# Ordering of the Pool engine's MoE routing setup in a hand-synchronised two-block transformer kernel

A Trainium2 kernel in raw Bass, reviewed for correctness before it was run.

## The reference

~~~python
import math
import jax, jax.numpy as jnp
from jax import lax
import numpy as np
D_MODEL = 1024
BATCH = 1
SEQ = 256
DEPTH = 2
CHUNK = 64
POOL_WIDTH = D_MODEL // 2
POOL_WINDOWS = (2, 4, 8, 16)
N_POOL_GROUPS = len(POOL_WINDOWS)
POOL_GROUP = POOL_WIDTH // N_POOL_GROUPS
SB_WIDTH = D_MODEL - POOL_WIDTH
SB_HEAD_DIM = 64
SB_HEADS = SB_WIDTH // SB_HEAD_DIM
Q_BLOCK = 128
IN_WIDTH = POOL_WIDTH + 3 * SB_WIDTH
D_FF = 2816
N_EXPERTS = 8
TOP_K = 2
EXPERT_FF = 2816
MOE_BLOCK = 256
N_DENSE = (DEPTH + 1) // 2
N_MOE = DEPTH // 2
DN_ALPHA = (2 * DEPTH) ** 0.25
DN_BETA = (8 * DEPTH) ** -0.25
LN_EPS = 1e-5
def layer_norm(x, g, b):
    xf = x.astype(jnp.float32)
    mu = jnp.mean(xf, axis=-1, keepdims=True)
    xc = xf - mu
    var = jnp.mean(xc * xc, axis=-1, keepdims=True)
    y = xc * lax.rsqrt(var + LN_EPS) * g.astype(jnp.float32) + b.astype(jnp.float32)
    return y.astype(x.dtype)
def pool_mixer(u, pool_w, pool_scale):
    B, S, _ = u.shape
    ug = u.astype(jnp.float32).reshape(B, S, N_POOL_GROUPS, POOL_GROUP)
    cs = jnp.cumsum(ug, axis=1)
    pos = jnp.arange(S)
    outs = []
    for gi, w in enumerate(POOL_WINDOWS):
        c = cs[:, :, gi]
        lagged = jnp.pad(c, ((0, 0), (w, 0), (0, 0)))[:, :S]
        cnt = jnp.minimum(pos + 1, w).astype(jnp.float32)[None, :, None]
        outs.append((c - lagged) / cnt - ug[:, :, gi])
    d = jnp.stack(outs, axis=2)
    y = jnp.einsum('bsgc,gcd->bsgd', d, pool_w.astype(jnp.float32))
    y = y.reshape(B, S, POOL_WIDTH) * pool_scale.astype(jnp.float32)
    return y.astype(u.dtype)
def stick_breaking_attention(q, k, v):
    S = q.shape[2]
    scale = 1.0 / math.sqrt(SB_HEAD_DIM)
    outs = []
    for blk in range(S // Q_BLOCK):
        start = blk * Q_BLOCK
        end = start + Q_BLOCK
        qb = q[:, :, start:end].astype(jnp.float32)
        kb = k[:, :, :end].astype(jnp.float32)
        vb = v[:, :, :end].astype(jnp.float32)
        z = jnp.einsum('bhtd,bhsd->bhts', qb, kb) * scale
        t_idx = start + jnp.arange(Q_BLOCK)[:, None]
        s_idx = jnp.arange(end)[None, :]
        mask = s_idx < t_idx
        log_1m_beta = jnp.where(mask, jax.nn.log_sigmoid(-z), 0.0)
        between = lax.cumsum(log_1m_beta, axis=3, reverse=True) - log_1m_beta
        att = jnp.where(mask, jnp.exp(jax.nn.log_sigmoid(z) + between), 0.0)
        outs.append(jnp.einsum('bhts,bhsd->bhtd', att, vb))
    return jnp.concatenate(outs, axis=2).astype(q.dtype)
def swiglu(x, wg, wu, wd):
    return (jax.nn.silu(x @ wg) * (x @ wu)) @ wd
def moe_ffn(x, router, wg, wu, wd):
    B, S, D = x.shape
    T = B * S
    A = T * TOP_K
    xf = x.reshape(T, D)
    logits = xf.astype(jnp.float32) @ router.astype(jnp.float32)
    top_logits, top_idx = lax.top_k(logits, TOP_K)
    gates = jax.nn.softmax(top_logits, axis=-1)
    flat_e = top_idx.reshape(-1)
    flat_tok = jnp.repeat(jnp.arange(T, dtype=jnp.int32), TOP_K)
    flat_g = gates.reshape(-1)
    order = jnp.argsort(flat_e)
    sorted_e = flat_e[order]
    counts = jnp.zeros((N_EXPERTS,), jnp.int32).at[flat_e].add(1)
    padded = ((counts + MOE_BLOCK - 1) // MOE_BLOCK) * MOE_BLOCK
    start = jnp.cumsum(counts) - counts
    pend = jnp.cumsum(padded)
    pstart = pend - padded
    rank = jnp.arange(A, dtype=jnp.int32) - start[sorted_e]
    dest = pstart[sorted_e] + rank
    n_slots = ((A + MOE_BLOCK - 1) // MOE_BLOCK) * MOE_BLOCK + N_EXPERTS * MOE_BLOCK
    n_blocks = n_slots // MOE_BLOCK
    slot_tok = jnp.zeros((n_slots,), jnp.int32).at[dest].set(flat_tok[order])
    slot_g = jnp.zeros((n_slots,), jnp.float32).at[dest].set(flat_g[order])
    block_e = jnp.minimum(
        jnp.searchsorted(pend, jnp.arange(n_blocks, dtype=jnp.int32) * MOE_BLOCK, side='right'),
        N_EXPERTS - 1)
    xs = xf[slot_tok].reshape(n_blocks, MOE_BLOCK, D)
    def expert_block(args):
        xb, e = args
        return swiglu(xb, wg[e], wu[e], wd[e])
    ys = lax.map(expert_block, (xs, block_e)).reshape(n_slots, D)
    out = jnp.zeros((T, D), jnp.float32).at[slot_tok].add(ys.astype(jnp.float32) * slot_g[:, None])
    return out.astype(x.dtype).reshape(B, S, D)
def first_inputs(seed: int = 0) -> dict:
    key = jax.random.key(seed)
    ks = jax.random.split(key, 24)
    f32 = jnp.float32
    nrm = lambda k, shape, s: jax.random.normal(k, shape, f32) * s
    x = jax.random.normal(ks[0], (BATCH, SEQ, D_MODEL), f32)
    ln_in_g = 1.0 + nrm(ks[1], (D_MODEL,), 0.02)
    ln_in_b = nrm(ks[2], (D_MODEL,), 0.02)
    w_in = nrm(ks[3], (DEPTH, D_MODEL, IN_WIDTH), D_MODEL ** -0.5)
    w_in = w_in.at[:, :, POOL_WIDTH + 2 * SB_WIDTH:].multiply(DN_BETA)
    pool_w = nrm(ks[4], (DEPTH, N_POOL_GROUPS, POOL_GROUP, POOL_GROUP), POOL_GROUP ** -0.5)
    pool_scale = 1.0 + nrm(ks[5], (DEPTH, POOL_WIDTH), 0.1)
    w_out = nrm(ks[6], (DEPTH, D_MODEL, D_MODEL), D_MODEL ** -0.5) * DN_BETA
    ln1_g = 1.0 + nrm(ks[7], (DEPTH, D_MODEL), 0.02)
    ln1_b = nrm(ks[8], (DEPTH, D_MODEL), 0.02)
    ffn_wg = nrm(ks[9], (N_DENSE, D_MODEL, D_FF), D_MODEL ** -0.5)
    ffn_wu = nrm(ks[10], (N_DENSE, D_MODEL, D_FF), D_MODEL ** -0.5)
    ffn_wd = nrm(ks[11], (N_DENSE, D_FF, D_MODEL), D_FF ** -0.5) * DN_BETA
    moe_router = nrm(ks[12], (N_MOE, D_MODEL, N_EXPERTS), D_MODEL ** -0.5)
    moe_wg = nrm(ks[13], (N_MOE, N_EXPERTS, D_MODEL, EXPERT_FF), D_MODEL ** -0.5)
    moe_wu = nrm(ks[14], (N_MOE, N_EXPERTS, D_MODEL, EXPERT_FF), D_MODEL ** -0.5)
    moe_wd = nrm(ks[15], (N_MOE, N_EXPERTS, EXPERT_FF, D_MODEL), EXPERT_FF ** -0.5) * DN_BETA
    ln2_g = 1.0 + nrm(ks[16], (DEPTH, D_MODEL), 0.02)
    ln2_b = nrm(ks[17], (DEPTH, D_MODEL), 0.02)
    return {"x": x, "ln_in_g": ln_in_g, "ln_in_b": ln_in_b, "w_in": w_in, "pool_w": pool_w,
            "pool_scale": pool_scale, "w_out": w_out, "ln1_g": ln1_g, "ln1_b": ln1_b,
            "ffn_wg": ffn_wg, "ffn_wu": ffn_wu, "ffn_wd": ffn_wd, "moe_router": moe_router,
            "moe_wg": moe_wg, "moe_wu": moe_wu, "moe_wd": moe_wd, "ln2_g": ln2_g, "ln2_b": ln2_b}
def first_block(x, ln_in_g, ln_in_b, w_in, pool_w, pool_scale, w_out, ln1_g, ln1_b,
              ffn_wg, ffn_wu, ffn_wd, moe_router, moe_wg, moe_wu, moe_wd, ln2_g, ln2_b):
    B, S, _ = x.shape
    h = layer_norm(x, ln_in_g, ln_in_b)
    for layer in range(DEPTH):
        proj = h @ w_in[layer]
        u_pool = proj[..., :POOL_WIDTH]
        qkv = proj[..., POOL_WIDTH:].reshape(B, S, 3, SB_HEADS, SB_HEAD_DIM)
        qkv = jnp.transpose(qkv, (2, 0, 3, 1, 4))
        y_pool = pool_mixer(u_pool, pool_w[layer], pool_scale[layer])
        y_sb = stick_breaking_attention(qkv[0], qkv[1], qkv[2])
        y_sb = jnp.transpose(y_sb, (0, 2, 1, 3)).reshape(B, S, SB_WIDTH)
        mix = jnp.concatenate([y_pool, y_sb], axis=-1) @ w_out[layer]
        h = layer_norm(DN_ALPHA * h + mix, ln1_g[layer], ln1_b[layer])
        if layer % 2 == 0:
            i = layer // 2
            f = swiglu(h, ffn_wg[i], ffn_wu[i], ffn_wd[i])
        else:
            i = layer // 2
            f = moe_ffn(h, moe_router[i], moe_wg[i], moe_wu[i], moe_wd[i])
        h = layer_norm(DN_ALPHA * h + f, ln2_g[layer], ln2_b[layer])
    return h
HG_HEADS = 4
HG_KDIM = 128
HG_VDIM = 128
HG_CHUNK = 64
ATT_GROUPS = ((128, 1), (512, 4), (2048, 16))
N_GROUPS = 3
ATT_HEADS = 4
ATT_DIM = 128
ROPE_THETA = 500000.0
ROPE_DIM = ATT_DIM // 4
D_FF_2 = 4 * D_MODEL
EPS = 1e-6
HG_QK_W = HG_HEADS * HG_KDIM
HG_V_W = HG_HEADS * HG_VDIM
ATT_W = ATT_HEADS * ATT_DIM
ATT_QKV_W = 3 * N_GROUPS * ATT_W
SPLITS = (HG_QK_W, HG_QK_W, HG_V_W, HG_V_W, ATT_QKV_W, D_MODEL, D_MODEL)
N_IN = HG_QK_W + HG_QK_W + HG_V_W + HG_V_W + ATT_QKV_W + D_MODEL + D_MODEL
def rms_norm(x, g):
    xf = x.astype(jnp.float32)
    y = xf * lax.rsqrt(jnp.mean(xf * xf, axis=-1, keepdims=True) + EPS)
    return (y * g.astype(jnp.float32)).astype(x.dtype)
def partial_rope(t, cos, sin):
    tf = t.astype(jnp.float32)
    c = cos[:, None, :]
    s = sin[:, None, :]
    half = ROPE_DIM // 2
    r1 = tf[..., :half]
    r2 = tf[..., half:ROPE_DIM]
    out = jnp.concatenate([r1 * c - r2 * s, r2 * c + r1 * s, tf[..., ROPE_DIM:]], axis=-1)
    return out.astype(t.dtype)
def hgrn2_chunked(q, log_f, k, v):
    B, S, H, K = q.shape
    V = v.shape[-1]
    C = HG_CHUNK
    nc = S // C
    def chunks(t):
        return t.reshape(B, nc, C, H, t.shape[-1]).swapaxes(0, 1)
    causal = jnp.tril(jnp.ones((C, C), dtype=bool))[None, :, :, None, None]
    def step(state, xs):
        qc, gc, kc, vc = xs
        b = jnp.cumsum(gc, axis=1)
        rel = jnp.where(causal, b[:, :, None] - b[:, None, :], -jnp.inf)
        attn = jnp.einsum('bthk,btshk,bshk->bhts', qc, jnp.exp(rel), kc)
        o = (jnp.einsum('bhts,bshv->bthv', attn, vc)
             + jnp.einsum('bthk,bhkv->bthv', qc * jnp.exp(b), state))
        b_last = b[:, -1]
        k_dec = kc * jnp.exp(b_last[:, None] - b)
        state = state * jnp.exp(b_last)[..., None] + jnp.einsum('bshk,bshv->bhkv', k_dec, vc)
        return state, o
    state0 = jnp.zeros((B, H, K, V), jnp.float32)
    _, o = lax.scan(step, state0, (chunks(q), chunks(log_f), chunks(k), chunks(v)))
    return o.swapaxes(0, 1).reshape(B, S, H, V)
def dilated_window_attention(q, k, v, window, dilation):
    B, S, H, Dh = q.shape
    L = window // dilation
    period = dilation * L
    Sp = -(-S // period) * period
    M = Sp // dilation
    nb = M // L
    pad = Sp - S
    def to_blocks(t):
        t = jnp.pad(t, ((0, 0), (0, pad), (0, 0), (0, 0)))
        t = t.reshape(B, M, dilation, H, Dh)
        t = t.transpose(0, 2, 3, 1, 4)
        return t.reshape(B, dilation, H, nb, L, Dh)
    def with_prev(t):
        prev = jnp.pad(t, ((0, 0), (0, 0), (0, 0), (1, 0), (0, 0), (0, 0)))[:, :, :, :-1]
        return jnp.concatenate([prev, t], axis=4)
    qb = to_blocks(q).astype(jnp.float32)
    kw = with_prev(to_blocks(k)).astype(jnp.float32)
    vw = with_prev(to_blocks(v)).astype(jnp.float32)
    scores = jnp.einsum('bzhnqd,bzhnkd->bzhnqk', qb, kw) * (Dh ** -0.5)
    i = jnp.arange(L)[:, None]
    j = jnp.arange(2 * L)[None, :]
    delta = L + i - j
    band = (delta >= 0) & (delta <= L)
    n = jnp.arange(nb)[:, None, None]
    mask = band[None] & ((n > 0) | (j[None] >= L))
    scores = jnp.where(mask, scores, -jnp.inf)
    m = jnp.max(scores, axis=-1, keepdims=True)
    p = jnp.exp(scores - m)
    den = jnp.sum(p, axis=-1, keepdims=True)
    o = jnp.einsum('bzhnqk,bzhnkd->bzhnqd', p, vw) / den
    lse = (m + jnp.log(den))[..., 0]
    o = o.reshape(B, dilation, H, M, Dh).transpose(0, 3, 1, 2, 4).reshape(B, Sp, H, Dh)[:, :S]
    lse = lse.reshape(B, dilation, H, M).transpose(0, 3, 1, 2).reshape(B, Sp, H)[:, :S]
    return o, lse
def second_inputs(seed: int = 0) -> dict:
    key = jax.random.key(seed)
    ks = jax.random.split(key, 13)
    f32 = jnp.float32
    nrm = lambda k, shape, scale: jax.random.normal(k, shape, f32) * scale
    return {
        "x": nrm(ks[0], (BATCH, SEQ, D_MODEL), 1.0),
        "norm1_g": 1.0 + nrm(ks[1], (DEPTH, D_MODEL), 0.02),
        "w_in": nrm(ks[2], (DEPTH, D_MODEL, N_IN), D_MODEL ** -0.5),
        "hg_lower_bounds": nrm(ks[3], (DEPTH, HG_QK_W), 1.0),
        "hg_norm_g": 1.0 + nrm(ks[4], (DEPTH, HG_V_W), 0.02),
        "w_branch_a": nrm(ks[5], (DEPTH, HG_V_W, D_MODEL), HG_V_W ** -0.5),
        "w_branch_b": nrm(ks[6], (DEPTH, ATT_W, D_MODEL), ATT_W ** -0.5),
        "w_out": nrm(ks[7], (DEPTH, D_MODEL, D_MODEL), D_MODEL ** -0.5),
        "norm2_g": 1.0 + nrm(ks[8], (DEPTH, D_MODEL), 0.02),
        "w_up": nrm(ks[9], (DEPTH, D_MODEL, D_FF_2), D_MODEL ** -0.5),
        "w_down": nrm(ks[10], (DEPTH, D_FF_2, D_MODEL), D_FF_2 ** -0.5),
        "final_norm_g": 1.0 + nrm(ks[11], (D_MODEL,), 0.02),
    }
def second_block(x, norm1_g, w_in, hg_lower_bounds, hg_norm_g, w_branch_a, w_branch_b,
              w_out, norm2_g, w_up, w_down, final_norm_g):
    B, S, _ = x.shape
    f32 = jnp.float32
    split_idx = [int(c) for c in np.cumsum(SPLITS)[:-1]]
    pos = jnp.arange(S, dtype=f32)
    inv_freq = ROPE_THETA ** (-jnp.arange(0, ROPE_DIM, 2, dtype=f32) / ROPE_DIM)
    ang = pos[:, None] * inv_freq[None, :]
    cos, sin = jnp.cos(ang), jnp.sin(ang)
    lb_all = jnp.cumsum(jax.nn.softmax(hg_lower_bounds.astype(f32), axis=0), axis=0)
    lb_all = lb_all - lb_all[0:1]
    for l in range(DEPTH):
        h = rms_norm(x, norm1_g[l])
        z = h @ w_in[l]
        zq, zf, zi, zg, zatt, za, zb = jnp.split(z, split_idx, axis=-1)
        q_hg = jax.nn.silu(zq.astype(f32)).reshape(B, S, HG_HEADS, HG_KDIM)
        lb = lb_all[l]
        log_f = jnp.logaddexp(jnp.log(lb), jnp.log1p(-lb) + jax.nn.log_sigmoid(zf.astype(f32)))
        log_f = log_f.reshape(B, S, HG_HEADS, HG_KDIM)
        k_hg = -jnp.expm1(log_f)
        v_hg = zi.astype(f32).reshape(B, S, HG_HEADS, HG_VDIM)
        o_hg = hgrn2_chunked(q_hg, log_f, k_hg, v_hg)
        o_hg = rms_norm(o_hg, hg_norm_g[l].reshape(HG_HEADS, HG_VDIM))
        o_hg = o_hg * jax.nn.sigmoid(zg.astype(f32)).reshape(B, S, HG_HEADS, HG_VDIM)
        o_hg = o_hg.reshape(B, S, HG_V_W).astype(x.dtype)
        qkv = zatt.reshape(B, S, 3, N_GROUPS, ATT_HEADS, ATT_DIM)
        outs, lses = [], []
        for g, (window, dilation) in enumerate(ATT_GROUPS):
            qg = partial_rope(qkv[:, :, 0, g], cos, sin)
            kg = partial_rope(qkv[:, :, 1, g], cos, sin)
            vg = qkv[:, :, 2, g]
            o_g, lse_g = dilated_window_attention(qg, kg, vg, window, dilation)
            outs.append(o_g)
            lses.append(lse_g)
        w_grp = jax.nn.softmax(jnp.stack(lses, axis=0), axis=0)
        o_att = jnp.sum(w_grp[..., None] * jnp.stack(outs, axis=0), axis=0)
        o_att = o_att.reshape(B, S, ATT_W).astype(x.dtype)
        y = (jax.nn.sigmoid(za) * (o_hg @ w_branch_a[l])
             + jax.nn.sigmoid(zb) * (o_att @ w_branch_b[l]))
        x = x + y @ w_out[l]
        h2 = rms_norm(x, norm2_g[l])
        x = x + jnp.square(jax.nn.relu(h2 @ w_up[l])) @ w_down[l]
    return rms_norm(x, final_norm_g)
def setup_inputs(seed=0):
    out = dict(first_inputs(seed))
    for name, value in second_inputs(seed + 1).items():
        if name != "x":
            out[name + "_2"] = value
    return out
def reference(
    x, ln_in_g, ln_in_b, w_in, pool_w, pool_scale, w_out, ln1_g, ln1_b, ffn_wg, ffn_wu, ffn_wd,
    moe_router, moe_wg, moe_wu, moe_wd, ln2_g, ln2_b, norm1_g_2, w_in_2, hg_lower_bounds_2,
    hg_norm_g_2, w_branch_a_2, w_branch_b_2, w_out_2, norm2_g_2, w_up_2, w_down_2,
    final_norm_g_2,
):
    x = first_block(
        x, ln_in_g, ln_in_b, w_in, pool_w, pool_scale, w_out, ln1_g, ln1_b, ffn_wg, ffn_wu,
        ffn_wd, moe_router, moe_wg, moe_wu, moe_wd, ln2_g, ln2_b,
    )
    return second_block(
        x, norm1_g_2, w_in_2, hg_lower_bounds_2, hg_norm_g_2, w_branch_a_2, w_branch_b_2,
        w_out_2, norm2_g_2, w_up_2, w_down_2, final_norm_g_2,
    )
_drawn_inputs = setup_inputs
def setup_inputs(seed=0):
    import zlib
    import numpy as np
    out = dict(_drawn_inputs(seed))
    spreads = {}
    factors = {'norm1_g_2': 5.761, 'hg_lower_bounds_2': 3.783, 'hg_norm_g_2': 7.642}
    for name, (base, spread) in spreads.items():
        noise = np.random.default_rng([zlib.crc32(name.encode()), seed]).standard_normal(out[name].shape)
        drawn = base * np.exp(spread * noise) if base else spread * noise
        out[name] = __import__('jax').numpy.asarray(drawn.astype(out[name].dtype))
    for name, factor in factors.items():
        out[name] = (out[name] * factor).astype(out[name].dtype)
    return out
~~~

## The kernel before

This version failed with a data race:

~~~text
RaceCondition: Single-core race (core 0)
WRITE(mixer1_mag0) without proper synchronization with prior op WRITE(moe_total) which is Pool instruction #39, but this WRITE is only synchronized with Pool instructions through #32.
Prior Instruction I-4952 :  PL Memset out=[dt.float32@moe_total_set:[[2048, 128], [1, 2048]]] mode=Const constant=0  update:S[zeroed]++1
Current Instruction I-4516 : ACT Activation out=[dt.float32@mixer1_mag0_set+384:[[768, 128], [1, 384]]] in=[dt.float32@bank5_set:[[512, 128], [1, 384]], 0, 1, 0] func=ActivationFunctionType.Abs  update:S[own_act]++1
Prior Instruction Traceback:
  File 
~~~

Parts that the change does not touch are left out, as marked.

~~~python
from contextlib import ExitStack, contextmanager
import numpy as np
import concourse.bass as bass
from concourse import mybir
F32 = mybir.dt.float32
F32R = mybir.dt.float32r
I8 = mybir.dt.int8
I32 = mybir.dt.int32
ALU = mybir.AluOpType
ACT = mybir.ActivationFunctionType
AX = mybir.AxisListType.X
P = 128
D = 1024
S = 256
TT = S // P
KT = D // P
DEPTH = 2
ALPHA = (2 * DEPTH) ** 0.25
LN_EPS = 1e-5
RMS_EPS = 1e-6
POOL_W = 512
POOL_WINDOWS = (2, 4, 8, 16)
SB_HEADS = 8
SB_DIM = 64
FF = 2816
FT = FF // P
E = 8
SLOTS = 128
OVER = 3
HG_HEADS = 4
ATT_HEADS = 4
ATT_GROUPS = 3
DILATIONS = (1, 4, 16)
ROPE_DIM = 32
ROPE_THETA = 500000.0
# ... lines 36 to 38 left out
BIG = 30000.0
MASKED = -3.0e30
CHUNK = 2048
PIECE = CHUNK // 2
RAW = 5
PAIRS = 4
TAIL = 3
HG_LEVELS = (64, 32, 16, 8, 4, 2, 1)
MIXER_COLS = (("u", 0, 0), ("u", 1, 1), ("q", 0, 2), ("k", 0, 4), ("v", 0, 6), ("q", 1, 3), ("k", 1, 5), ("v", 1, 7))
LAYER_COLS = (2, 3, 0, 1, 4, 5, 6, 7) + tuple(range(8, 34))
N_MIXER = 2 * len(MIXER_COLS) + KT
N_FFN = 2 * FT + FT
N_EXPERT = 2 * FT + FT
N_LAYER = 2 * len(LAYER_COLS) + 8 + KT + NT2 + NT2
# ... lines 53 to 157 left out
AT_MIXER = (0, N_MIXER + N_FFN)
AT_FFN = N_MIXER
AT_MOE = 2 * N_MIXER + N_FFN
AT_LAYER = (AT_MOE + E * N_EXPERT, AT_MOE + E * N_EXPERT + N_LAYER)
N_PIECES = AT_LAYER[1] + N_LAYER
# ... lines 163 to 180 left out
class Chip:
    def __init__(self, nc, A, const_at, ctx):
# ... lines 183 to 195 left out
        self.banks = [ctx.enter_context(nc.psum_tensor(f"bank{i}", [P, 512], F32))[:, :] for i in range(8)]
# ... lines 197 to 203 left out
    def sb(self, name, n, dt=F32):
        return self.ctx.enter_context(self.nc.sbuf_tensor(name, [P, n], dt))[:, :]
    def sem(self, name):
        if name not in self.sems:
            self.sems[name] = self.ctx.enter_context(self.nc.semaphore(name))
# ... lines 209 to 226 left out
    def area(self, name):
        with ExitStack() as stack:
            def take(what, n, a=None, b=None, dt=F32):
                v = stack.enter_context(self.nc.sbuf_tensor(f"{name}_{what}", [P, n], dt))[:, :]
# ... lines 231 to 289 left out
def tensor_tail(k, x, tiles, first_bank, ready):
    T = k.nc.tensor
# ... lines 292 to 300 left out
def tensor_transposes(k, src, ready):
    T = k.nc.tensor
# ... lines 303 to 388 left out
def scalar_residual_norm(k, end):
# ... lines 390 to 392 left out
    scalar_layer_norm(k, 1)
def norm_ready(k, t):
    return k.sem("normed"), 2 * k.normed - 1 + t
def scalar_gains(k, g, b):
    k.nc.scalar.wait_ge(*norm_ready(k, 1))
    k.nc.scalar.dma_start(k.gains[:, 0, :], g.partition_broadcast(P)).then_inc(k.sem("loaded_gains"), 16)
    k.nc.scalar.dma_start(k.gains[:, 1, :], b.partition_broadcast(P)).then_inc(k.sem("loaded_gains"), 16)
# ... lines 400 to 515 left out
def gpsimd_pool(k, m, layer):
    G, own = k.nc.gpsimd, k.own_pool
    G.wait_ge(k.sem("projected"), 8 * layer + 2)
    src = m.uT
# ... lines 520 to 532 left out
def tensor_pool(k, m, layer):
    T = k.nc.tensor
# ... lines 535 to 545 left out
def scalar_pool(k, m, layer):
    A_ = k.nc.scalar
# ... lines 548 to 557 left out
def vector_pool(k, m, layer):
    V = k.nc.vector
# ... lines 560 to 578 left out
def tensor_mixer(k, m, layer):
    T = k.nc.tensor
    sides = mixer_sides(tensor_pool(k, m, layer), [tensor_stick(k, m, layer, w) for w in range(2)])
    T.wait_ge(k.sem("loaded_shared"), 16)
    T.wait_ge(k.sem("loaded_consts"), 32)
    tensor_transposes(k, k.h, [norm_ready(k, t) for t in range(TT)])
    for c, (name, j, _) in enumerate(MIXER_COLS):
        for half in range(2):
# ... lines 587 to 637 left out
    vector_transposes(k)
    for i in range(16 + KT - TAIL):
        vector_lows(k, k.weights, base + i + PAIRS - 1)
        sides.at(i)
        if layer == 1 and i == 3:
            vector_lower_bounds(k)
    vector_lows(k, k.weights, base + N_MIXER)
    sides.finish()
    vector_residual_norm(k, 0, base + N_MIXER, (k.sem("loaded_gains"), 32 * (2 * layer + 1)))
def gpsimd_mixer(k, m, layer):
    gpsimd_pool(k, m, layer)
def bound_columns(k):
    at = k.const_at["vecs"]["hg_lb"]
    return k.vecs[:, at:at + 4], k.vecs[:, at + 4:at + 8], k.lbs[:, 16:20], k.lbs[:, 20:24], k.lbs[:, 24:28]
def vector_lower_bounds(k):
    V, own = k.nc.vector, k.own_dve
    lb0, lb1, x_, n_, l_ = bound_columns(k)
    V.tensor_tensor(x_, lb1, lb0, ALU.subtract).then_inc(k.sem("bounds_apart"), 1)
    V.memset(k.lbs[:, 0:4], -1.0e30)
    V.memset(k.lbs[:, 8:12], 0.0)
    V.wait_ge(k.sem("bounds_apart"), 1)
    V.wait_ge(k.sem("bounds_soft"), 1)
    V.scalar_tensor_tensor(out=k.lbs[:, 4:8], in0=x_, scalar=0.0, in1=l_, op0=ALU.min, op1=ALU.subtract).then_inc(
        own.sem, 1)
    V.wait_ge(own.sem, own.up())
    V.tensor_tensor(k.lbs[:, 12:16], k.lbs[:, 4:8], x_, ALU.subtract).then_inc(own.sem, 1)
    V.wait_ge(own.sem, own.up())
def scalar_lower_bounds(k):
    A_, own = k.nc.scalar, k.own_act
    lb0, lb1, x_, n_, l_ = bound_columns(k)
    A_.wait_ge(k.sem("bounds_apart"), 1)
    A_.activation(n_, x_, ACT.Abs).then_inc(own.sem, 1)
    A_.wait_ge(own.sem, own.up())
    A_.activation(l_, n_, ACT.Exp, scale=-1.0).then_inc(own.sem, 1)
    A_.wait_ge(own.sem, own.up())
    A_.activation(l_, l_, ACT.Ln, bias=1.0).then_inc(k.sem("bounds_soft"), 1)
class FfnArea:
    def __init__(self, take):
        self.levels_in = take("levels_in", (len(HG_LEVELS) + 1) * P)
        self.hid = [take(n, FT * S, FT, dt=F32R) for n in ("hid_high", "hid_low")]
        self.gate = [take(f"gate{i}", 512, 2) for i in range(2)]
def tensor_ffn(k, m):
    T = k.nc.tensor
    tensor_transposes(k, k.h, [norm_ready(k, t) for t in range(TT)])
    for j in range(FT // 2):
        for which in range(2):
            for half in range(2):
                piece = tensor_piece(k, k.weights)
                if j == 0 and which == 0:
                    T.wait_ge(*x_ready(k, half))
                if j >= 2 and half == 0:
                    T.wait_ge(k.sem("gate_out" if which == 0 else "gated"), j - 1)
                product(k, piece, k.x, half, 2 * (j % 2) + which, False).then_inc(k.used, 1)
    for i in range(FT - TAIL):
        piece = tensor_piece(k, k.weights)
        T.wait_ge(k.sem("hid_low"), i // 2 + 1)
        for t in range(TT):
            mm = row_product(k, piece, m.hid, i, t, FT, 4)
        mm.then_inc(k.used, 1)
    tensor_tail(k, m.hid, FT, 4, lambda i: (k.sem("hid_low"), i // 2 + 1))
def scalar_ffn(k, m):
    A_, base = k.nc.scalar, AT_FFN
    A_.wait_ge(*norm_ready(k, 1))
    A_.dma_start(k.second_const, k.A["const_second"]).then_inc(k.sem("loaded_second"), 16)
    A_.dma_start(m.levels_in, k.A["const_levels"]).then_inc(k.sem("loaded_levels"), 16)
    scalar_gains(k, k.A["ln2_g"][0:1, :], k.A["ln2_b"][0:1, :])
    scalar_transposes(k)
    for j in range(FT // 2):
        at = base + 4 * j
        scalar_casts(k, k.weights, at + PAIRS - 1)
        scalar_casts(k, k.weights, at + PAIRS)
        A_.wait_ge(k.used, at + 2)
        if j >= 2:
            A_.wait_ge(k.sem("hid_low"), j - 1)
        A_.activation(m.gate[j % 2], tile2(k.banks[2 * (j % 2)]), ACT.Silu).then_inc(k.sem("gate_out"), 1)
        scalar_casts(k, k.weights, at + PAIRS + 1)
        scalar_casts(k, k.weights, at + PAIRS + 2)
        A_.wait_ge(k.sem("gated"), j + 1)
        A_.copy(m.hid[0][:, 2 * j:2 * j + 2, :], m.gate[j % 2]).then_inc(k.sem("hid_high"), 1)
    for i in range(FT - TAIL):
        scalar_casts(k, k.weights, base + 2 * FT + i + PAIRS - 1)
    scalar_casts(k, k.weights, base + N_FFN)
    scalar_residual_norm(k, base + N_FFN)
def vector_ffn(k, m):
    V, base = k.nc.vector, AT_FFN
    vector_transposes(k)
    for j in range(FT // 2):
        at = base + 4 * j
        vector_lows(k, k.weights, at + PAIRS + 2)
        V.wait_ge(k.used, at + 4)
        V.wait_ge(k.sem("gate_out"), j + 1)
        V.tensor_tensor(m.gate[j % 2], tile2(k.banks[2 * (j % 2) + 1]), m.gate[j % 2], ALU.mult).then_inc(
            k.sem("gated"), 1)
        V.wait_ge(k.sem("hid_high"), j + 1)
        V.tensor_tensor(m.hid[1][:, 2 * j:2 * j + 2, :], m.gate[j % 2], m.hid[0][:, 2 * j:2 * j + 2, :].bitcast(F32),
                        ALU.subtract).then_inc(k.sem("hid_low"), 1)
    for i in range(FT - TAIL):
        vector_lows(k, k.weights, base + 2 * FT + i + PAIRS - 1)
    vector_lows(k, k.weights, base + N_FFN)
    vector_residual_norm(k, 4, base + N_FFN, (k.sem("loaded_gains"), 32 * 2))
def gpsimd_ffn(k, m):
    G = k.nc.gpsimd
    G.wait_ge(k.sem("loaded_levels"), 16)
    G.tensor_copy(k.hg_levels.rearrange("p l s -> p (l s)"), m.levels_in).then_inc(k.sem("levels_made"), 1)
class MoeArea:
    def __init__(self, take):
        self.router = take("router", KT * E, KT)
        self.router_split = take("router_split", KT * 2 * E, KT, dt=F32R)
        self.logits_T = take("logits_T", S)
        self.r = {n: take(n, TT * E, TT) for n in ("logits", "first", "rest", "second", "t0", "t1")}
        self.r.update({n: take(n, TT * (E + 1), TT) for n in ("sel", "gate")})
        self.mx = take("mx", 8)
        self.base = take("base", 2 * TT * (E + 1), 2, TT)
        self.pick, self.pickg = take("pick", TT * P, TT), take("pickg", TT * P, TT)
        self.pickT = [take(f"pickT{i}", TT * P, TT) for i in range(2)]
        self.xs = [[take(f"xs_{n}{i}", KT * SLOTS, KT, dt=F32R) for n in ("high", "low")] for i in range(2)]
        self.y = [take(f"y{i}", D) for i in range(2)]
        self.hidT = [take(n, FT * SLOTS, FT, dt=F32R) for n in ("hidT_high", "hidT_low")]
        self.gate_s, self.hid_s = [take(f"gate_s{i}", 256) for i in range(2)], [take(f"hid_s{i}", 256) for i in range(2)]
        self.total = take("total", TT * D, TT)
def tensor_route(k, m):
    T = k.nc.tensor
    ident, ones = k.shared_const("ident"), k.shared_const("ones")
    tensor_transposes(k, k.h, [norm_ready(k, t) for t in range(TT)])
    T.wait_ge(*x_ready(k, 1))
    T.wait_ge(k.sem("router_low"), 1)
    for i in range(KT):
        for v in k.x:
            mm = T.matmul(k.banks[4][0:2 * E, 0:S], m.router_split[:, i, :], v[:, i, :],
                          start=(i == 0 and v is k.x[0]), stop=(i == KT - 1 and v is k.x[1]))
    mm.then_inc(k.sem("logits"), 1)
    T.wait_ge(k.sem("logits_copied"), 1)
    for t in range(TT):
        mm = T.transpose(k.banks[5][:, t * 2 * E:(t + 1) * 2 * E], m.logits_T[0:2 * E, t * P:(t + 1) * P],
                         ident[0:2 * E, 0:2 * E])
    mm.then_inc(k.sem("logits_turned"), 1)
    T.wait_ge(k.sem("routed"), 1)
    bank, sel = k.banks[5], m.r["sel"]
    T.matmul(bank[:, 0:E], k.upto, sel[:, 0, 0:E], start=True, stop=True)
    T.matmul(bank[:, E:2 * E], k.upto, sel[:, 1, 0:E], start=True, stop=False)
    T.matmul(bank[:, E:2 * E], ones, sel[:, 0, 0:E], start=False, stop=True)
    T.matmul(bank[:, 2 * E:3 * E], ones, sel[:, 0, 0:E], start=True, stop=False)
    T.matmul(bank[:, 2 * E:3 * E], ones, sel[:, 1, 0:E], start=False, stop=True).then_inc(k.sem("ranked"), 1)
def scalar_route(k, m):
    A_ = k.nc.scalar
    A_.dma_start(m.router, k.A["moe_router"][0].rearrange("(k p) e -> p k e", p=P)).then_inc(
        k.sem("loaded_router"), 16)
    scalar_gains(k, k.A["ln2_g"][1:2, :], k.A["ln2_b"][1:2, :])
    scalar_transposes(k)
    A_.wait_ge(k.sem("loaded_router"), 16)
    A_.copy(m.router_split[:, :, 0:E], m.router).then_inc(k.sem("router_high"), 1)
    A_.wait_ge(k.sem("logits"), 1)
    A_.copy(m.logits_T[0:2 * E, :], k.banks[4][0:2 * E, 0:S]).then_inc(k.sem("logits_copied"), 1)
    A_.wait_ge(k.sem("second_apart"), 1)
    A_.activation(m.mx[:, 4:6], m.mx[:, 4:6], ACT.Exp).then_inc(k.sem("second_share"), 1)
def vector_route(k, m):
    V, own, r, mx = k.nc.vector, k.own_dve, m.r, m.mx
    ones = k.shared_const("ones")
    def in_turn(inst):
        inst.then_inc(own.sem, 1)
        V.wait_ge(own.sem, own.up())
    def bc(col):
        return col.unsqueeze(2).to_broadcast((P, TT, E))
    def choose(source, sel, col):
        in_turn(V.tensor_reduce(mx[:, col:col + 2], source, AX, ALU.max))
        in_turn(V.tensor_tensor(r["t0"], source, bc(mx[:, col:col + 2]), ALU.is_equal))
        for t in range(TT):
            in_turn(V.tensor_tensor_scan(r["t1"][:, t, :], ones[:, 0:E], r["t0"][:, t, :], 0.0, ALU.mult, ALU.add))
        in_turn(V.tensor_scalar(r["t1"], r["t1"], 1.0, None, ALU.is_equal))
        in_turn(V.tensor_tensor(sel, r["t0"], r["t1"], ALU.mult))
    vector_transposes(k)
    V.wait_ge(k.sem("router_high"), 1)
    V.tensor_tensor(m.router_split[:, :, E:2 * E], m.router, m.router_split[:, :, 0:E].bitcast(F32),
                    ALU.subtract).then_inc(k.sem("router_low"), 1)
    vector_lows(k, k.weights, AT_MOE + 1)
    V.wait_ge(k.sem("logits_turned"), 1)
    parts = k.banks[5][:, 0:TT * 2 * E].rearrange("p (t i e) -> p t i e", t=TT, i=2)
    in_turn(V.tensor_copy(r["logits"], parts[:, :, 0, :]))
    in_turn(V.tensor_tensor(r["logits"], r["logits"], parts[:, :, 1, :], ALU.add))
    choose(r["logits"], r["first"], 0)
    in_turn(V.scalar_tensor_tensor(out=r["rest"], in0=r["first"], scalar=-3.0e38, in1=r["logits"],
                                   op0=ALU.mult, op1=ALU.add))
    choose(r["rest"], r["second"], 2)
    V.tensor_tensor(mx[:, 4:6], mx[:, 2:4], mx[:, 0:2], ALU.subtract).then_inc(k.sem("second_apart"), 1)
    V.wait_ge(k.sem("second_share"), 1)
    in_turn(V.tensor_scalar(mx[:, 6:8], mx[:, 4:6], 1.0, None, ALU.add))
    in_turn(V.reciprocal(mx[:, 6:8], mx[:, 6:8]))
    in_turn(V.tensor_tensor(mx[:, 4:6], mx[:, 4:6], mx[:, 6:8], ALU.mult))
    in_turn(V.tensor_tensor(r["t0"], r["first"], bc(mx[:, 6:8]), ALU.mult))
    in_turn(V.tensor_tensor(r["t1"], r["second"], bc(mx[:, 4:6]), ALU.mult))
    V.wait_ge(k.sem("zeroed"), 4)
    in_turn(V.tensor_tensor(r["gate"][:, :, 0:E], r["t0"], r["t1"], ALU.add))
    V.tensor_tensor(r["sel"][:, :, 0:E], r["first"], r["second"], ALU.add).then_inc(k.sem("routed"), 1)
    V.wait_ge(k.sem("routed"), 1)
    vector_lows(k, k.weights, AT_MOE + 2)
    V.wait_ge(k.sem("ranked"), 1)
    ranks = k.banks[5][:, 0:2 * E].rearrange("p (t e) -> p t e", t=TT)
    in_turn(V.tensor_scalar(m.base[:, 0, :, 0:E], ranks, -1.0, None, ALU.add))
    in_turn(V.tensor_scalar(m.base[:, 1, :, 0:E], ranks, -1.0 - SLOTS, None, ALU.add))
def gpsimd_route(k, m):
    for v in (m.total, m.r["sel"], m.r["gate"], m.base):
        k.nc.gpsimd.memset(v, 0.0).then_inc(k.sem("zeroed"), 1)
def vector_over(k):
    V, own = k.nc.vector, k.own_dve
    ones = k.shared_const("ones")
    table, table_i = k.tables[:, 0:32], k.tables[:, 32:64].bitcast(I32)
    over, order, hit = table[:, 0:8], table[:, 8:16], table[:, 24:32]
    def in_turn(inst):
        inst.then_inc(own.sem, 1)
        V.wait_ge(own.sem, own.up())
    in_turn(V.tensor_scalar(over, k.banks[5][:, 2 * E:3 * E], float(SLOTS), None, ALU.is_gt))
    in_turn(V.tensor_tensor_scan(order, ones[:, 0:E], over, 0.0, ALU.mult, ALU.add))
    for j in range(OVER):
        in_turn(V.tensor_scalar(hit, order, float(j + 1), None, ALU.is_equal))
        in_turn(V.tensor_tensor(hit, hit, over, ALU.mult))
        in_turn(V.tensor_reduce(table[:, 16 + 4 + j:17 + 4 + j], hit, AX, ALU.max))
        in_turn(V.tensor_tensor(hit, hit, k.iota[:, 0:E], ALU.mult))
        in_turn(V.tensor_reduce(table[:, 16 + j:17 + j], hit, AX, ALU.add))
    in_turn(V.tensor_copy(table[:, 19:20], table[:, 20:21]))
    in_turn(V.tensor_scalar(table[:, 20:23], table[:, 20:23], -float(E), float(E), ALU.mult, ALU.add))
    in_turn(V.tensor_tensor(table[:, 20:23], table[:, 20:23], table[:, 16:19], ALU.add))
    V.tensor_copy(table_i[:, 16:23], table[:, 16:23]).then_inc(k.sem("tabled"), 1)
class Turn:
    def __init__(self, m, st, n, column, block, over):
        self.st, self.n, self.column, self.block, self.over = st, n, column, block, over
        self.xs, self.y, self.pickT = m.xs[n % 2], m.y[n % 2], m.pickT[n % 2]
        self.base = N_EXPERT * (n - E) if over else AT_MOE + N_EXPERT * n
def vector_gather(k, m, u):
    V, n = k.nc.vector, u.n
    if n:
        V.wait_ge(k.sem("pickT_turned"), n)
    for t in range(TT):
        V.tensor_scalar(m.pick[:, t, :], k.iota, m.base[:, u.block, t, u.column], m.r["sel"][:, t, u.column],
                        ALU.is_equal, ALU.mult).then_inc(k.sem("picked"), 1)
    V.wait_ge(k.sem("picked"), 2 * n + 2)
    for t in range(TT):
        V.tensor_scalar(m.pickg[:, t, :], m.pick[:, t, :], m.r["gate"][:, t, u.column], None, ALU.mult).then_inc(
            k.sem("weighed"), 1)
    yield
    for g in range(2):
        yield
        V.wait_ge(k.sem("xs_high"), 2 * n + g + 1)
        at = (slice(None), slice(4 * g, 4 * g + 4))
        V.tensor_tensor(u.xs[1][at], k.banks[6 + g].rearrange("p (k s) -> p k s", k=4), u.xs[0][at].bitcast(F32),
                        ALU.subtract).then_inc(k.sem("xs_low"), 1)
        yield
    yield
    yield
def tensor_gather(k, m, u):
    T, n = k.nc.tensor, u.n
    yield
    T.wait_ge(k.sem("picked"), 2 * n + 2)
    for g in range(2):
        if u.over:
            T.wait_ge(k.sem("added"), 4 * n)
        elif n >= 2:
            T.wait_ge(k.sem("added"), 4 * (n - 2) + 3 + g)
        elif n == 1 and g == 0:
            T.wait_ge(k.sem("pickT_made"), 1)
        elif n == 1:
            T.wait_ge(k.sem("xs_low"), 2)
        for i in range(4):
            for t in range(TT):
                kk = 4 * g + i
                mm = T.matmul(k.banks[6 + g][:, i * P:(i + 1) * P], k.h[:, t, kk * P:(kk + 1) * P], m.pick[:, t, :],
                              start=(t == 0), stop=(t == TT - 1))
        mm.then_inc(k.sem("xs_gathered"), 1)
        yield
        yield
    T.wait_ge(k.sem("weighed"), 2 * n + 2)
    T.wait_ge(k.sem("xs_low"), 2 * n + 1)
    for t in range(TT):
        mm = T.transpose(k.banks[6][:, t * P:(t + 1) * P], m.pickg[:, t, :], k.shared_const("ident"))
    mm.then_inc(k.sem("pickT_turned"), 1)
    yield
    yield
def scalar_gather(k, m, u):
    A_, n = k.nc.scalar, u.n
    yield
    for g in range(2):
        yield
        A_.wait_ge(k.sem("xs_gathered"), 2 * n + g + 1)
        A_.copy(u.xs[0][:, 4 * g:4 * g + 4, :], k.banks[6 + g].rearrange("p (k s) -> p k s", k=4)).then_inc(
            k.sem("xs_high"), 1)
        yield
    yield
    A_.wait_ge(k.sem("pickT_turned"), n + 1)
    A_.copy(u.pickT, tile2(k.banks[6][:, 0:2 * P])).then_inc(k.sem("pickT_made"), 1)
    yield
def tensor_scatter(k, m, u):
    T, n = k.nc.tensor, u.n
    T.wait_ge(k.sem("y_made_act"), n + 1)
    T.wait_ge(k.sem("y_made_dve"), n + 1)
    for i in range(4):
        t, half = divmod(i, 2)
        if i == 0:
            ahead = n + 1 < E
            T.wait_ge(k.sem("pickT_made"), n + 2 if ahead else n + 1)
        elif i == 1:
            T.wait_ge(k.sem("xs_low"), 2 * (n + 2 if ahead else n + 1))
        else:
            T.wait_ge(k.sem("added"), 4 * n + i - 1)
        T.matmul(k.banks[6 + half], u.pickT[:, t, :], u.y[:, half * 512:(half + 1) * 512], start=True,
                 stop=True).then_inc(k.sem("scattered"), 1)
        yield
    yield
def vector_scatter(k, m, u):
    V, n = k.nc.vector, u.n
    for i in range(4):
        t, half = divmod(i, 2)
        yield
        V.wait_ge(k.sem("scattered"), 4 * n + i + 1)
        cols = m.total[:, t, half * 512:(half + 1) * 512]
        V.tensor_tensor(cols, cols, k.banks[6 + half], ALU.add).then_inc(k.sem("added"), 1)
    yield
def no_scatter():
    for _ in range(5):
        yield
def in_order(*work):
    for g in work:
        yield from g
def tensor_expert(k, m, u, sides):
    T, n, st = k.nc.tensor, u.n, u.st
    ident = k.shared_const("ident")
    def turn(j):
        bank = k.banks[2 + j % 2]
        T.wait_ge(k.sem("expert_gated"), 11 * n + j + 1)
        if j >= 2:
            T.wait_ge(k.sem("hidT_low"), 11 * n + j - 1)
        for i in range(2):
            mm = T.transpose(bank[:, i * P:(i + 1) * P], m.hid_s[j % 2][:, i * P:(i + 1) * P], ident)
        mm.then_inc(k.sem("hid_turned"), 1)
    for j in range(FT // 2):
        for part in range(4):
            piece = tensor_piece(k, st)
            if j == 0 and part == 0:
                T.wait_ge(k.sem("xs_low"), 2 * n + 2)
            if j >= 2 and part == 0:
                T.wait_ge(k.sem("expert_gated"), 11 * n + j - 1)
            for kk in range(2):
                i = 2 * part + kk
                mm = three(T, k.banks[j % 2], [v[:, i, :] for v in u.xs], [v[:, kk, :] for v in piece],
                           start=(i == 0), stop=(i == KT - 1))
            mm.then_inc(st.used, 1)
            if part % 2:
                sides.at(4 * j + part)
        if j:
            turn(j - 1)
    turn(FT // 2 - 1)
    for i in range(FT):
        piece = tensor_piece(k, st)
        if i % 2 == 0:
            T.wait_ge(k.sem("hidT_low"), 11 * n + i // 2 + 1)
        if i == 0 and n:
            T.wait_ge(k.sem("y_made_act"), n)
            T.wait_ge(k.sem("y_made_dve"), n)
        for half in range(2):
            mm = three(T, k.banks[4 + half], [v[:, i, :] for v in m.hidT],
                       [v[:, 0, half * 512:(half + 1) * 512] for v in piece], start=(i == 0), stop=(i == FT - 1))
        mm.then_inc(st.used, 1)
def scalar_expert(k, m, u, sides):
    A_, n, st = k.nc.scalar, u.n, u.st
    base = u.base
    ahead = len(st.high) - 1
    def turn(j):
        A_.wait_ge(k.sem("hid_turned"), 11 * n + j + 1)
        A_.copy(m.hidT[0][:, 2 * j:2 * j + 2, :], tile2(k.banks[2 + j % 2][:, 0:2 * P])).then_inc(
            k.sem("hidT_high"), 1)
    for j in range(FT // 2):
        for part in range(4):
            scalar_casts(k, st, base + 4 * j + part + ahead)
            if part % 2:
                sides.at(4 * j + part)
        if j:
            turn(j - 1)
        A_.wait_ge(st.used, base + 4 * j + 4)
        if j >= 2:
            A_.wait_ge(k.sem("hid_turned"), 11 * n + j - 1)
        A_.activation(m.gate_s[j % 2], k.banks[j % 2][:, 0:256], ACT.Silu).then_inc(k.sem("expert_gate"), 1)
    scalar_casts(k, st, base + 2 * FT + ahead)
    turn(FT // 2 - 1)
    for i in range(1, FT):
        scalar_casts(k, st, base + 2 * FT + i + ahead)
    A_.wait_ge(st.used, base + N_EXPERT)
    A_.copy(u.y[:, 0:512], k.banks[4]).then_inc(k.sem("y_made_act"), 1)
def vector_expert(k, m, u, sides):
    V, n, st = k.nc.vector, u.n, u.st
    base = u.base
    ahead = len(st.high) - 1
    def turn(j):
        at = (slice(None), slice(2 * j, 2 * j + 2))
        V.wait_ge(k.sem("hidT_high"), 11 * n + j + 1)
        V.tensor_tensor(m.hidT[1][at], tile2(k.banks[2 + j % 2][:, 0:2 * P]), m.hidT[0][at].bitcast(F32),
                        ALU.subtract).then_inc(k.sem("hidT_low"), 1)
    for j in range(FT // 2):
        for part in range(4):
            vector_lows(k, st, base + 4 * j + part + ahead)
            if part % 2:
                sides.at(4 * j + part)
        if j:
            turn(j - 1)
# ... lines 1039 to 1093 left out
def overflow(k, m, take):
    nc = k.nc
    table_i = k.tables[:, 32:64].bitcast(I32)
    for q in (nc.tensor, nc.vector, nc.scalar, nc.gpsimd, nc.sync):
        q.wait_ge(k.sem("tabled"), 1)
    any_over = nc.values_load(table_i[0:1, 19:20], min_val=0, max_val=1)
# ... lines 1100 to 1167 left out
def scalar_rms(k, t, scratch, ready):
    A_ = k.nc.scalar
# ... lines 1170 to 1173 left out
def vector_rms(k, t, dst, gain, gains_ready):
    V = k.nc.vector
# ... lines 1176 to 1184 left out
def vector_add(k, first_bank, t, ready):
    V = k.nc.vector
# ... lines 1187 to 1198 left out
CHUNKS = layer_chunks()
EVICTED = {by: sum(c[1] == by for c in CHUNKS) for by in (True, False)}
# ... lines 1201 to 1205 left out
ZF, Q, VH, GH, QK, VA, AB = (0, 1), (2, 3), (4, 5), (6, 7), 8, 20, 26
AT_RECUR, AT_ROPE, AT_ATT = 4, 2 * QK + 2, 2 * AB
# ... lines 1208 to 1411 left out
def tensor_rope(k, a, layer):
    T = k.nc.tensor
# ... lines 1414 to 1560 left out
def layer_columns(k, layer, n, half):
    T = k.nc.tensor
# ... lines 1563 to 1569 left out
def tensor_layer_first(k, a, layer, src):
    T = k.nc.tensor
    sides = Sides()
    tensor_transposes(k, src, [norm_ready(k, t) for t in range(TT)])
    sides.add(AT_RECUR, tensor_recurrence(k, a, layer))
    sides.add(AT_ROPE, tensor_rope(k, a, layer))
# ... lines 1576 to 1628 left out
def gpsimd_layer_first(k, a, layer):
    G = k.nc.gpsimd
    G.wait_ge(*norm_ready(k, 1))
    G.memset(a.att[:, :, 0:2, :], 0.0).then_inc(k.sem("hg_cleared"), 1)
def norm_source(k, t):
# ... lines 1634 to 1636 left out
def branch_pieces(k, src, which, i, sides, at, ready):
    T = k.nc.tensor
# ... lines 1639 to 1651 left out
def tensor_layer_second(k, a, layer):
    T = k.nc.tensor
# ... lines 1654 to 1749 left out
AT_UP = 2 * len(LAYER_COLS) + 8 + KT
def tensor_mlp(k, m, layer):
    T = k.nc.tensor
    tensor_transposes(k, m.xn, [norm_ready(k, t) for t in range(TT)])
    for j in range(NT2 // 2):
        for half in range(2):
# ... lines 1756 to 1806 left out
def gpsimd_mlp(k, m, layer):
    G = k.nc.gpsimd
# ... lines 1809 to 1834 left out
def final_norm(k):
    q, V, s = k.nc.scalar, k.nc.vector, k.nc.sync
    q.wait_ge(*norm_ready(k, 1))
    q.dma_start(k.gains[:, 0, :], k.A["final_norm_g_2"].partition_broadcast(P)).then_inc(k.sem("loaded_final"), 16)
    for t in range(TT):
        scalar_rms(k, t, k.gains[:, 1, :], norm_source(k, t))
    k.normed += 1
    for t in range(TT):
        vector_rms(k, t, k.h[:, t, :], k.gains[:, 0, :], (k.sem("loaded_final"), 16))
        s.wait_ge(*norm_ready(k, t))
        s.dma_start(k.A["out"][0, t * P:(t + 1) * P, :], k.h[:, t, :]).then_inc(k.sem("stored"), 16)
    s.wait_ge(k.sem("stored"), 16 * TT)
# ... lines 1847 to 1911 left out
INPUTS = ("x", "ln_in_g", "ln_in_b", "w_in", "pool_w", "w_out", "ln1_g", "ln1_b", "ffn_wg", "ffn_wu", "ffn_wd",
# ... lines 1913 to 1932 left out
def declare(nc, arrays):
    A = {}
    for n, a in arrays.items():
        A[n] = nc.dram_tensor("in_" + n, a.shape, mybir.dt.from_np(a.dtype), kind="ExternalInput").ap()
    A["out"] = nc.dram_tensor("out_0", (1, S, D), F32, kind="ExternalOutput").ap()
# ... lines 1938 to 1947 left out
~~~

## The change

The MoE routing stage clears its output accumulator, selection, gate and slot-base tiles on the Pool engine while the other engines compute the router logits. The MoE tiles reuse the SBUF space of the second mixer. The revision therefore makes Pool wait for the layer norm that closes that mixer before clearing anything. It uses the same `norm_ready` helper that the other engines use at stage entry.

~~~diff
--- before.py
+++ after.py
@@ -834,8 +834,9 @@
     ranks = k.banks[5][:, 0:2 * E].rearrange("p (t e) -> p t e", t=TT)
     in_turn(V.tensor_scalar(m.base[:, 0, :, 0:E], ranks, -1.0, None, ALU.add))
     in_turn(V.tensor_scalar(m.base[:, 1, :, 0:E], ranks, -1.0 - SLOTS, None, ALU.add))
 def gpsimd_route(k, m):
+    k.nc.gpsimd.wait_ge(*norm_ready(k, 1))
     for v in (m.total, m.r["sel"], m.r["gate"], m.base):
         k.nc.gpsimd.memset(v, 0.0).then_inc(k.sem("zeroed"), 1)
 def vector_over(k):
     V, own = k.nc.vector, k.own_dve
~~~

## The check

The check is the build for the chip, then a run in the instruction-level simulator with its race detector on. The run must end, and the outputs must be finite and agree with the reference within bounds. The ways it can end:

A. it passes
B. a data race: two accesses to the same memory (SBUF, PSUM or DRAM) that nothing orders, a PSUM bank conflict among them
C. a semaphore race: a wait that different increments can meet, or an increment or clear that is not ordered with a wait and can change what the wait sees
D. deadlock or hang: instructions wait on each other for ever, whether the build finds the cycle, the simulator stops, or the run times out
E. NaN or inf turns up in an output or on the way
F. wrong values: finite, but they differ from the reference by more than the check allows
G. a read of memory that was never written or still holds another tile's data, or an access out of bounds
H. the build refuses the kernel: no space, an operand or instruction that the hardware rules do not allow, or a check of the builder such as low-precision accumulation
I. the chip stops the program with an error

## The review, before the run

**The reported race.** Pool's `memset(m.total)` landed before ACT's `Abs` write to `mixer1_mag0`. The MoE area reuses the mixer's bytes, and Pool had nothing left to wait on after `gpsimd_pool(k, m, 1)`. The engines are independent instruction streams ordered only by semaphores (the Trainium skill, "Trainium Architecture — The Big Picture"). Emission order alone therefore protected nothing.

**Does the wait cover every mixer access?** `norm_ready(k, 1)` returns `("normed", 2 * k.normed)`, the second tile of the latest norm.
- DVE appears to raise it: in `final_norm` the increment belongs with `vector_rms`, and ACT, PE and SP only wait on it.
- DVE: its mixer work precedes `vector_residual_norm` in its own queue.
- PE: that norm takes `base + N_MIXER`, the mixer's last piece, as its end mark. All PE reads of mixer tiles should lie behind it.
- ACT: `scalar_residual_norm` ends in `scalar_layer_norm(k, 1)`, which feeds the norm, so the `mag0` writes lie behind it too.
- Pool: its own pooling results feed the `w_out` product, so they are covered transitively.

All four memsets follow the wait in Pool's queue, so `sel`, `gate` and `base` are covered as well as `total`.

**Is the count the right one?** `norm_ready` reads `k.normed` while the program is emitted. If it already included the norm closing the MoE, Pool would wait on DVE while DVE waited on `zeroed`, and the kernel would hang.
- No visible line of `tensor_route`, `scalar_route` or `vector_route` advances `k.normed`.
- `overflow` puts `q.wait_ge(k.sem("tabled"), 1)` on Pool. `tabled` depends on `ranked`, then `routed`, then `zeroed` reaching 4, so the memsets must be emitted before it. The MoE's closing norm needs the overflow result and comes later.
- The count cannot be one norm too old either. The MoE tiles alias the mixer's, so the mixer area, with its norm, was emitted and released first. `tensor_route` and `scalar_gains` use the same helper in this stage.

**Deadlock.** The awaited norm belongs to the mixer and needs nothing from `zeroed`. Pool's earlier work, gated by `projected` at 10 for layer 1, is already issued. No cycle found.

**Consumers of the cleared tiles.**
- There are four increments of `zeroed` against `V.wait_ge(k.sem("zeroed"), 4)`.
- DVE writes `gate` and `sel` only after that wait. `base` and `total` follow later in the same queue.
- PE reads `sel` after `routed`. The later clear cannot erase routing results.

**Other early writers in this stage.** `scalar_route` starts the DMA into `m.router` before its own norm wait. ACT has by then passed the mixer's residual norm statistics, which need the final PE products, so the old readers should be finished. This is inferred because the body of `scalar_layer_norm` is not shown.

**MoE buffers and banks.**
- `pick` and `pickg` are rewritten after `pickT_turned` reaches n. `picked` and `weighed` advance by two per turn.
- Gather n ≥ 2 waits for `added` at 4(n−2)+3 and 4(n−2)+4, which frees banks 6 and 7 respectively.
- Scatter n waits for `pickT_made` and `xs_low` of the gather issued ahead of it.
- Banks 4 and 5 wait for both `y_made` counts after the first expert.
- The ranking groups in bank 5 run one after another, so a later `start=True` does not break an unfinished sum.

**Other Pool stages.** `gpsimd_ffn` waits on `loaded_levels`, whose DMA follows a norm wait. `gpsimd_layer_first` already uses this same wait before its memset. `gpsimd_mlp` is not visible.

**Numerics, shapes, build.** No operand, shape or arithmetic changes. The new instruction is an ordinary Pool semaphore wait already used elsewhere.

**Least trusted place.** The emission-time value of `k.normed` is well constrained by the argument above. The larger doubt is everything after the middle of the second mixer: the earlier run stopped there and says nothing about the MoE, the overflow branch or the two later layers. A second aliasing race in hidden code is the main remaining risk.

Chances: A 0.70, B 0.14, C 0.03, D 0.05, E 0.01, F 0.04, G 0.02, H 0.01, I 0.00.

Forecast: A

## The result

The version passed the check. It also gave the right result on a Trainium2 chip.

## Why

**What went wrong before.** In the failed run the prior operation is Pool's memset of `moe_total`, and the current one is an ACT `Abs` write to `mixer1_mag0`. The two tensors have different names but overlap in SBUF.

The instruction numbers show the order was backwards. The memset is I-4952 and the `Abs` is I-4516, so the mixer write stands earlier in the program yet ran later. `gpsimd_mixer` only calls `gpsimd_pool`, and `gpsimd_route` began with the memsets. Pool therefore reached the MoE stage while ACT was still inside the second mixer.

**What orders them now.** `k.nc.gpsimd.wait_ge(*norm_ready(k, 1))` stands before the loop over `(m.total, m.r["sel"], m.r["gate"], m.base)`. `norm_ready` returns `k.sem("normed"), 2 * k.normed - 1 + t`. With `t = 1` the target is `2 * k.normed`, the second tile of the newest norm.

The norm that closes the mixer comes last in DVE's part of that stage. DVE runs `sides.finish()` and then `vector_residual_norm(k, 0, base + N_MIXER, ...)`. A wait on its last increment therefore puts DVE's mixer work before all four memsets; for the other engines' mixer work the order rests on what that norm itself waits for, which is mostly in lines left out. The passing run, with this one line as the only difference, confirms that the order suffices for the reported pair.

**Why the wait does not hang.** In code order, Pool's new wait comes first in `gpsimd_route`, and its memsets follow. DVE's `V.wait_ge(k.sem("zeroed"), 4)` stands in `vector_route`, and the norm that closes the MoE comes after that on DVE.

Pool waits for the mixer's norm, which needs nothing from `zeroed`. DVE then waits for Pool's four increments, one for each view in the loop. The chain runs one way, and the run ended.

**Why the values stay right.** DVE writes `r["gate"]` and `r["sel"]` only after the `zeroed` wait. PE reads `sel` after `k.sem("routed")`. `base` is written after `ranked`, and `total` is first added to after `scattered`. A later clear cannot wipe any of these, so delaying the memsets changes no result.

**Slips that would have broken it (not run).**
- Had the wait been put after the loop, `m.total` would have been cleared as early as before, and the same pair would be unordered.
- Had `k.normed` already counted the MoE's closing norm when the line was emitted, Pool would wait for a norm that DVE reaches only after its `zeroed` wait. Neither would move.
- Had an older count been used, the wait would be met before the second mixer ended. It would order nothing against `mixer1_mag0`.

**What the evidence does not settle.** The increments of `normed` and, apart from the `k.normed += 1` in `final_norm`, the places where `k.normed` advances lie in lines left out, so their exact values are inferred from the helper and from the passing run. No run tests whether `norm_ready(k, 0)` would also have been enough. The pass shows that the stages after the mixer hold together under this input. It does not show that the overflow branch was taken.

## On a chip

A simulator pass follows one timing of the engines, while on a chip they run as independent instruction streams; that the engines are independent rests on the Trainium skill, "Trainium Architecture — The Big Picture". For this version that gap was checked, since it also gave the right result on a Trainium2 chip; other inputs, and repeated runs, are not shown.

## The review in hindsight

The forecast was right. The deciding step was "Is the count the right one?", which bounded the emission-time value of `k.normed` from both sides. On the upper side it used the dependence of `tabled` on `ranked`, `routed` and `zeroed`. On the lower side it used the fact that the aliased mixer area had to be emitted first. That argued against both the hang and the wait that comes too early, though the lines that advance the count for these norms are not shown.

The check of consumers closed the remaining danger of a late clear, by placing every DVE write of `gate` and `sel` behind the wait for four increments.

The review did not use the instruction numbers in the tool message. I-4952 ran before I-4516, which shows directly that Pool had overtaken the emission order, and would have supported its account of the cause more firmly than the argument from `gpsimd_pool` alone.

Its main reserve, a second aliasing race in hidden code, did not come true. Without those lines it was fair to leave some chance there.

## What to carry to other kernels

When areas of hand-synchronised SBUF are reused between stages, check the first write of every engine in the new stage, above all an engine with little work, because it can run far ahead of the others. A wait added there must stand before the first write that overlaps the old area and, together with the engine's earlier waits or drains, must cover all users of the overlapping bytes. If its target is computed while the program is emitted, check that the counter is neither one event too old, which can leave the last users of the old area unordered, nor one too new, which can close a cycle with the engine waiting for the new write.
